# A change to a kernel

A Trainium2 kernel in Tile. Each change is traced through the code before it is run; then its result is given, and at the end why.

## The inputs

From the reference program:

~~~python
D_MODEL = 1024
BATCH = 1
SEQ = 1024
DEPTH = 1
DEC_BATCH = 8
DEC_SEQ = 4
PAST_LEN = 2048
PAGE_SIZE = 128
SSM_WIDTH = D_MODEL // 2
SSM_GROUP = 16
N_SSM_GROUPS = SSM_WIDTH // SSM_GROUP
SSM_STATE = 64
SSM_BLOCK = 128
HEAD_DIM = 64
ATTN_WIDTH = D_MODEL - SSM_WIDTH
N_HEADS = ATTN_WIDTH // HEAD_DIM
N_KV_HEADS = 2
GQA_GROUP = N_HEADS // N_KV_HEADS
Q_WIDTH = N_HEADS * HEAD_DIM
KV_WIDTH = N_KV_HEADS * HEAD_DIM
WINDOW = 128
ROPE_THETA = 500000.0
ROPE_DIM = HEAD_DIM // 4
N_MEM = 256
MEM_HEADS = 4
MEM_HEAD_DIM = D_MODEL // MEM_HEADS
D_FF = 2816
RMS_EPS = 1e-6
IN_WIDTH = SSM_WIDTH + Q_WIDTH + 2 * KV_WIDTH
NEG_INF = -1e30
kernel_name = "hymba_s5_swa_sink_macaron_memory_step"
_first_inputs = setup_inputs
_narrow_inputs = setup_inputs
~~~

The reference program's inputs, by name, type and shape:

~~~text
x_prompt: float32 [1, 1024, 1024]
x_sample: float32 [8, 4, 1024]
state_ssm_re: float32 [8, 32, 64]
state_ssm_im: float32 [8, 32, 64]
cache_swa_k: float32 [8, 128, 2, 64]
cache_swa_v: float32 [8, 128, 2, 64]
cache_mem_k: float32 [8, 256, 4, 256]
cache_mem_v: float32 [8, 256, 4, 256]
mem_prompt: float32 [1, 256, 1024]
ffn1_pre_g: float32 [1024]
ffn1_w_gate: float32 [1024, 2816]
ffn1_w_up: float32 [1024, 2816]
ffn1_w_down: float32 [2816, 1024]
ffn1_post_g: float32 [1024]
mix_pre_g: float32 [1024]
w_in: float32 [1024, 1280]
ssm_a_re: float32 [32, 64]
ssm_a_im: float32 [32, 64]
ssm_log_step: float32 [32]
ssm_b_re: float32 [32, 64, 16]
ssm_b_im: float32 [32, 64, 16]
ssm_c_re: float32 [32, 16, 64]
ssm_c_im: float32 [32, 16, 64]
ssm_d: float32 [512]
ssm_w_glu: float32 [512, 512]
ssm_b_glu: float32 [512]
attn_sinks: float32 [8]
ssm_out_g: float32 [512]
attn_out_g: float32 [512]
w_out: float32 [1024, 1024]
mix_post_g: float32 [1024]
mem_norm_g: float32 [1024]
w_mem_q: float32 [1024, 1024]
w_mem_k: float32 [1024, 1024]
w_mem_v: float32 [1024, 1024]
w_mem_o: float32 [1024, 1024]
xa_pre_g: float32 [1024]
xa_post_g: float32 [1024]
ffn2_pre_g: float32 [1024]
ffn2_w_gate: float32 [1024, 2816]
ffn2_w_up: float32 [1024, 2816]
ffn2_w_down: float32 [2816, 1024]
ffn2_post_g: float32 [1024]
~~~

## The kernel

This version passes the check below. Parts that the changes do not touch are left out, as marked.

~~~python
import math
from contextlib import contextmanager
import concourse.bass as bass
import concourse.tile as tile
from concourse import mybir
F32 = mybir.dt.float32
F32R = mybir.dt.float32r
I32 = mybir.dt.int32
AF = mybir.ActivationFunctionType
ALU = mybir.AluOpType
AX = mybir.AxisListType
PSUM = bass.MemoryType.PSUM
NT = 352
NP = 1024
NTOK = 1056
NH = 22
EPS = 1e-6
ORDER = (2, 0, 1)
P_ATT, P_U, P_SSM, P_SWA, P_MEM, P_GLU = 10000, 20000, 0, 15000, 30000, 25000
LAG = (0, 0, 0, 54, 54, 0, 50)
MAGIC = 12582912.0
PASSES = ((0, 0), (0, 1), (1, 0))
G_FFN1_PRE, G_FFN1_POST, G_MIX_PRE, G_MIX_POST, G_XA_PRE, G_XA_POST, G_FFN2_PRE, G_FFN2_POST, G_MEM, G_CAT = range(10)
SP_W, SP_WS, SP_M, SP_C, SP_CS, SP_COS, SP_SIN, SP_N = 0, 64, 192, 320, 464, 592, 720, 848
def decoder_step(tc, a, o, dbg=None, upto=99):
    nc = tc.nc
    v, sc, gp, pe, sy = nc.vector, nc.scalar, nc.gpsimd, nc.tensor, nc.sync
    dbg = dbg or {}
    def pool(name, side):
        return tc.alloc_tile_pool(name=name, bufs=1, side=side, reuse_waits="tile")
    const = pool("const", "left")
    wp = pool("wp", "left")
    sm = pool("sm", "left")
    pbase = tc.alloc_tile_pool(name="pbase", bufs=1, space=PSUM)
    ps = [tc.alloc_tile_pool(name="psum", bufs=1, space=PSUM)]
# ... lines 36 to 38 left out
    def X(t, shape=(128, 8, NT), dtype=F32R):
        return xp[0].tile(list(shape), dtype, name=f"X{t}", tag=f"X{t}", bufs=2)
    def R(tag, shape, bufs=1, dtype=F32, p=None):
        return (p or rp[0]).tile(list(shape), dtype, name=tag, tag=tag, bufs=bufs)
    def K(i):
        return kp_.tile([128, 2816], F32, name=f"K{i}", tag=f"K{i}", bufs=1)
    def K8(i):
        return K(i).rearrange("p (k n) -> p k n", n=NT)
    def Q(n=NT):
        return sm.tile([128, NT], F32, name="q", tag="q", bufs=3)[:, :n]
    def S(n=NT):
        return sm.tile([128, NT], F32, name="sq", tag="sq", bufs=2)[:, :n]
    def tiny(w=8, tag="ti", bufs=12):
        return sm.tile([128, 8], F32, name=tag, tag=tag, bufs=bufs)[:, :w]
    turn = [ps[0]] * 6
    def bank():
        turn.append(turn.pop(0))
        return turn[-1].tile([128, 512], F32, name="mm", tag="mm", bufs=turn.count(turn[-1]))
    def pbank():
        return pbase.tile([128, 512], F32, name="px", tag="px", bufs=2)
    def wbank(tag, bufs=1):
        return ps[0].tile([128, 512], F32, name=tag, tag=tag, bufs=bufs)
    def at(base):
        tc.cur_priority = base
    @contextmanager
    def later(n):
        here = tc.cur_priority
        tc.cur_priority = here + n
        yield
        tc.cur_priority = here
    def cload(p, name, shape):
        t = p.tile(shape, F32, name="c_" + name)
        sy.dma_start(t, a[name])
        return t
    def scratch(name, shape):
        return tc.dram_tile(shape, F32, name=name)
    def dump(name, t):
        if name in dbg:
            sy.dma_start(dbg[name], t)
    def loadw(src):
        raw = wp.tile([128, 1024], F32, name="raw", tag="raw", bufs=2)
        sy.dma_start(raw, src)
        w = wp.tile([128, 2, 1024], F32R, name="w", tag="w", bufs=6)
        sc.activation(w[:, 0], raw, AF.Copy)
        gp.tensor_sub(w[:, 1], raw, w[:, 0].bitcast(F32))
        return w
    def mm3(p, w, col, x, k, first, last, n=NT):
        for i, (wa, xa) in enumerate(PASSES):
            pe.matmul(p, w[:, wa, col:col + 128], x[xa][:, k, :n],
                      start=first and i == 0, stop=last and i == 2)
    def sqsum(chunks, n=NT, eng=v):
        tot = sm.tile([128, NT], F32, name="tot", tag="tot", bufs=2)[:, :n]
        for i, c in enumerate(chunks):
            if i == 0:
                sc.activation(tot, c, AF.Square)
            else:
                q = S(n)
                sc.activation(q, c, AF.Square)
                eng.tensor_add(tot, tot, q)
        return tot
    def rsqrt(ms, y, t):
        v.tensor_scalar(y.bitcast(I32), ms.bitcast(I32), -0.5, float(0x5F1FFFF9), op0=ALU.mult, op1=ALU.add)
        v.scalar_tensor_tensor(t, y, -0.703952253, y, op0=ALU.mult, op1=ALU.mult)
        v.tensor_mul(t, t, ms)
        v.scalar_tensor_tensor(y, t, 0.703952253 * 2.38924456, y, op0=ALU.add, op1=ALU.mult)
        v.tensor_mul(t, y, y)
        v.tensor_mul(t, t, ms)
        v.tensor_scalar(ms, t, 0.375, -1.25, op0=ALU.mult, op1=ALU.add)
        v.tensor_mul(t, t, ms)
        v.scalar_tensor_tensor(y, t, 1.875, y, op0=ALU.add, op1=ALU.mult)
    def rstd(tot, n=NT, factor=1.0, tag="y", bufs=2, lag=0, cols=None, p=None):
        nb = -(-n // 128)
        nb += n % nb != 0
        w = n // nb
        p = pbank() if p is None else p
        with later(lag):
            for m in range(nb):
                pe.matmul(p[:w, m:m + 1], tot[:, m * w:m * w + w], ones[:, 0:1], start=True, stop=True)
        ms, r, t = tiny(nb), tiny(nb) if cols is None else cols, tiny(nb)
        v.tensor_scalar(ms[:w], p[:w, 0:nb], factor, EPS, op0=ALU.mult, op1=ALU.add)
        rsqrt(ms[:w], r[:w], t[:w])
        with later(lag // 2):
            for m in range(nb):
                pe.matmul(p[:, 8 + m * w:8 + m * w + w], r[:w, m:m + 1].to_broadcast([w, 128]), ident[:w, :w],
                          start=True, stop=True)
        y = sm.tile([128, NT], F32, name=tag, tag=tag, bufs=bufs)[:, :n]
        sc.activation(y, p[:, 8:8 + n], AF.Copy)
        return y
    def split(x, hi, lo, lo_eng):
        sc.activation(hi, x, AF.Copy)
        lo_eng.tensor_sub(lo, x, hi.bitcast(F32))
    def gain(i, k):
        return gains[:, i * 8 + k:i * 8 + k + 1]
    def normed(x, gi, rs, hi, lo):
        t = Q()
        v.scalar_tensor_tensor(t, x, gi, rs, op0=ALU.mult, op1=ALU.mult)
        split(t, hi, lo, gp)
    def halves(t, h, gi):
        hi, lo = X(t), X(t)
        for k in range(8):
            sc.activation(hi[:, k], h[:, k], AF.Copy, scale=gain(gi, k))
            v.scalar_tensor_tensor(lo[:, k], h[:, k], gain(gi, k), hi[:, k].bitcast(F32),
                                   op0=ALU.mult, op1=ALU.subtract)
        return hi, lo
    def pre_rstd(h, lag=0, eng=v):
        return rstd(sqsum([h[:, k] for k in range(8)], eng=eng), tag="rs", bufs=3, lag=lag)
    def prenorm(t, h, gi):
        return halves(t, h, gi) + (pre_rstd(h),)
    def postnorm(y, gi, resid, alone=False):
        rs = rstd(sqsum([y[:, k] for k in range(8)]))
        for k in range(8):
            v.scalar_tensor_tensor(y[:, k], y[:, k], gain(gi, k), rs, op0=ALU.mult, op1=ALU.mult)
            (v if alone and k % 3 == 2 else gp).tensor_add(y[:, k], resid(k), y[:, k])
    def ffn(xn, wg, wu, wd, order, home, finish, filler, ready=None):
        acc = {}
        def gate_up(w, t, h, j):
            pg, pu = bank(), bank()
            for p, ww in ((pg, w[0]), (pu, w[1])):
                for k in range(8):
                    mm3(p[:, :NT], ww, k * 128, xn[t], k, k == 0, k == 7)
            s, u = R("sg", [128, NT], 2), Q()
            v.tensor_mul(s, pg[:, :NT], xn[t][2])
            sc.activation(s, s, AF.Silu)
            v.tensor_mul(u, pu[:, :NT], xn[t][2])
            v.tensor_mul(s, s, u)
            split(s, h[:, j, 0], h[:, j, 1], v)
        def down(w, t, h, first):
            if first:
                acc[t] = K8(home[t])
            for cs in (range(4), range(4, 8)):
                p = {c: bank() for c in cs}
                for j in range(2):
                    for c in cs:
                        for i, (wa, xa) in enumerate(PASSES):
                            pe.matmul(p[c][:, :NT], w[j][:, wa, c * 128:c * 128 + 128], h[:, j, xa],
                                      start=j == 0 and i == 0, stop=j == 1 and i == 2)
                for c in cs:
                    if first:
                        sc.activation(acc[t][:, c], p[c][:, :NT], AF.Copy)
                    else:
                        v.tensor_add(acc[t][:, c], acc[t][:, c], p[c][:, :NT])
        for g in range(NH // 2):
            if g == 0 and ready:
                ws, ds = ready
            else:
                ws = [(loadw(wg[2 * g + j]), loadw(wu[2 * g + j])) for j in range(2)]
                ds = [loadw(wd[2 * g + j]) for j in range(2)]
            hid = {}
            def gu(t):
                hid[t] = R("hid", [128, 2, 2, NT], 3, F32R)
                for j in range(2):
                    gate_up(ws[j], t, hid[t], j)
                    filler()
            last = g == NH // 2 - 1
            for n in (0, 1, 3, 4, 2, 5) if last else (0, 1, 3, 2, 4, 5):
                what, t = "down" if n > 2 else "gu", order[n % 3]
                if what == "gu":
                    gu(t)
                else:
                    down(ds, t, hid[t], g == 0)
                    if last:
                        finish(t, acc[t])
                    else:
                        filler()
    ident = cload(const, "ident", [128, 128])
    gains = cload(const, "gains", [128, 88])
    ones = const.tile([128, 128], F32, name="ones")
    v.memset(ones, 1.0 / 1024)
    unit = const.tile([128, 128], F32, name="unit")
    v.memset(unit, 1.0)
    rho = const.tile([128, 32], F32, name="rho")
    for gi in (G_FFN1_POST, G_FFN2_POST):
        v.tensor_scalar(gains[:, gi * 8:gi * 8 + 8], gains[:, gi * 8:gi * 8 + 8], 0.5, None, op0=ALU.mult)
    spp = [scratch(f"sp{g}", [128, 2, SP_N]) for g in range(16)]
    spd = [spp[g // 2][:, g % 2] for g in range(32)]
    rd = scratch("rd", [128, 256])
    hd = [[scratch(f"h{i}_{t}", [128, 8, NT]) for t in range(3)] for i in range(3)]
    def memory_kv():
        def half():
            return wp.tile([128, 2, 1024], F32R, name="w", tag="w", bufs=6).rearrange(
                "p a (b n) -> p (a b) n", n=256)
        hi, lo = half(), half()
        tot = sm.tile([128, NT], F32, name="tot", tag="tot", bufs=2)[:, :256]
        for f in range(2):
            raw = wp.tile([128, 1024], F32, name="raw", tag="raw", bufs=2).rearrange("p (k n) -> p k n", n=256)
            sy.dma_start(raw, a["memT"][:, 4 * f:4 * f + 4])
            for i in range(4):
                k = 4 * f + i
                sc.activation(hi[:, k], raw[:, i], AF.Copy, scale=gain(G_MEM, k))
                v.scalar_tensor_tensor(lo[:, k], raw[:, i], gain(G_MEM, k), hi[:, k].bitcast(F32),
                                       op0=ALU.mult, op1=ALU.subtract)
                q = tot if k == 0 else S(256)
                sc.activation(q, raw[:, i], AF.Square)
                if k:
                    v.tensor_add(tot, tot, q)
        x = (hi, lo)
        rc = const.tile([128, 2], F32, name="rc")
        rs = rstd(tot, 256, cols=rc)
        for c in range(8):
            w = loadw(a["w_mem_k"][c])
            p = pbank()
            for k in range(8):
                mm3(p[:, :256], w, k * 128, x, k, k == 0, k == 7, 256)
            q = Q(256)
            v.tensor_mul(q, p[:, :256], rs)
            sc.dma_start(o["pmk"][:, c], q)
        for f in range(4):
            p = [pbank(), pbank()]
            for h in range(2):
                w = loadw(a["w_mem_v"][f, h])
                for i in range(4):
                    k = 4 * h + i
                    for m in range(2):
                        for n, (wa, xa) in enumerate(PASSES):
                            pe.matmul(p[m][:, :256], x[xa][:, k, m * 128:m * 128 + 128],
                                      w[:, wa, i * 256:i * 256 + 256], start=k == 0 and n == 0, stop=k == 7 and n == 2)
            for m in range(2):
                q = Q(256)
                v.tensor_scalar(q, p[m][:, :256], rc[:, m:m + 1], None, op0=ALU.mult)
                sc.dma_start(o["pmv"][:, m, f * 256:f * 256 + 256], q)
    def ssm_prep():
        B = K(3)
        pos = [0]
        def take(n):
            r = B[:, pos[0]:pos[0] + n]
            pos[0] += n
            assert pos[0] <= 2816
            return r
        def tt(out, x, y, op=ALU.mult):
            v.tensor_tensor(out, x, y, op)
        def stt(out, x, s, y, op0, op1):
            v.scalar_tensor_tensor(out, x, s, y, op0=op0, op1=op1)
        def ts(out, x, s1, s2=None, op0=ALU.mult, op1=None):
            if s2 is None:
                v.tensor_scalar(out, x, s1, None, op0=op0)
            else:
                v.tensor_scalar(out, x, s1, s2, op0=op0, op1=op1)
# ... lines 276 to 278 left out
        LR = lre.rearrange("p (g j) -> p g j", j=9)
        LI = lim.rearrange("p (g j) -> p g j", j=9)
        tbc, tbs = take(224), take(224)
        TBC = tbc.rearrange("p (k g) -> p k g", g=32)
        TBS = tbs.rearrange("p (k g) -> p k g", g=32)
        cre, cim = take(32), take(32)
        base = pos[0]
        def exp_(x, w):
            k, r, p, xc = w
            ts(xc, x, -87.0, 88.0, ALU.max, ALU.min)
            ts(k, xc, 1.4426950408889634, MAGIC, ALU.mult, ALU.add)
            ts(k, k, -MAGIC, None, ALU.add)
# ... lines 291 to 299 left out
        def phase1():
            sy.dma_start(par, a["ssm_par"])
            w = [take(32) for _ in range(12)]
            dt = exp_(ls, w[0:4])
# ... lines 304 to 319 left out
            S_ = [(-1) ** i / math.factorial(2 * i + 1) for i in range(8)][::-1]
            C_ = [(-1) ** i / math.factorial(2 * i) for i in range(9)][::-1]
# ... lines 322 to 354 left out
            while m < 8:
                br = LR[:, :, m:m + 1].to_broadcast([128, 32, m])
                bi = LI[:, :, m:m + 1].to_broadcast([128, 32, m])
                xr, xi = LR[:, :, 1:m + 1], LI[:, :, 1:m + 1]
                tt(u[:, :, :m], xr, br)
# ... lines 360 to 382 left out
            s0 = take(512)
            sy.dma_start(s0, a["s0"])
            R = s0[:, :256].rearrange("p (g b) -> p g b", b=8)
            Q = s0[:, 256:].rearrange("p (g b) -> p g b", b=8)
            ts(w[0], LI[:, :, 4], s1)
            tt(R, R, LR[:, :, 4:5].to_broadcast([128, 32, 8]))
            tt(Q, Q, w[0][:, :, None].to_broadcast([128, 32, 8]))
            tt(R, R, Q, ALU.subtract)
            sc.dma_start(rd, s0[:, :256])
        def tables(q):
            pos[0] = base
            C = take(512).rearrange("p (g c) -> p g c", c=128)
            Z = take(512).rearrange("p (g c) -> p g c", c=128)
# ... lines 396 to 399 left out
            for k in range(7):
                m = 1 << k
                bc = TBC[:, k, 4 * q:4 * q + 4][:, :, None].to_broadcast([128, 4, m])
                bs = TBS[:, k, 4 * q:4 * q + 4][:, :, None].to_broadcast([128, 4, m])
                tt(u[:, :, :m], C[:, :, :m], bc)
                tt(w[:, :, :m], Z[:, :, :m], bs)
# ... lines 406 to 412 left out
        def groups(q):
            pos[0] = base
            bc = take(256)
            sy.dma_start(bc, a["ssm_bc"][q])
            B1, B2, C1, C2 = (bc[:, 64 * i:64 * i + 64].rearrange("p (g h) -> p g h", h=16) for i in range(4))
            bb, bb2, t64 = (take(64).rearrange("p (g h) -> p g h", h=16) for _ in range(3))
            gs = slice(4 * q, 4 * q + 4)
            cr = cre[:, gs][:, :, None].to_broadcast([128, 4, 16])
            ci = cim[:, gs][:, :, None].to_broadcast([128, 4, 16])
            ts(B2, B2, s1)
            ts(C1, C1, s1)
# ... lines 424 to 434 left out
            def j3(x, n=9):
                return x.rearrange("p (j h) -> p j h", h=16)[:, :n]
            for i in range(4):
                g = 4 * q + i
                def hb(x, n):
                    return x[:, i][:, None, :].to_broadcast([128, n, 16])
                def jb(x, j0, n):
                    return x[:, g, j0:j0 + n][:, :, None].to_broadcast([128, n, 16])
                tt(j3(t1), hb(C1, 9), jb(LR, 0, 9))
                tt(j3(t2), hb(C2, 9), jb(LI, 0, 9))
# ... lines 445 to 450 left out
                tt(wt, t1[:, :128], t2[:, :128], ALU.subtract)
                yield
                p = pbank()
                pe.transpose(p[:, 0:128], wt, ident)
                sc.activation(w8[:, 0:128], p[:, 0:128], AF.Copy)
                sc.activation(w8[:, 128:192], p[:, 0:64], AF.Copy, scale=-1.0)
                kp = sm.tile([128, 256], F32, name="kp", tag="tot", bufs=2)
                gp.memset(kp[:16, 0:128], 0.0)
                p = pbank()
                pe.matmul(p[:16, 0:128], bb[:, i], clx[:, 0:128], start=True, stop=True)
                sc.activation(kp[:16, 128:256], p[:16, 0:128], AF.Copy)
                kd = scratch(f"kp{g}", [16, 256])
                sc.dma_start(kd, kp[:16])
                src = bass.AP(tensor=kd.tensor, offset=kd.offset + 16, ap=[[16, 8], [256, 16], [1, 128]])
                sc.dma_start(spd[g][:, SP_M:SP_M + 128], src)
                sc.dma_start(spd[g][:, SP_W:SP_W + 192], w8[:, 0:192])
                sc.dma_start(spd[g][:, SP_C:SP_C + 272], cx)
                yield
        for _ in range(11):
            yield
        phase1()
        yield
        for q in range(8):
            tables(q)
            yield
            yield
            yield from groups(q)
    mid, marks = {}, {}
    def load_x(i, src):
        x = K8(i)
        for k in range(0, 8, 2):
            sy.dma_start(x[:, k:k + 2], src[:, k:k + 2])
        return x
    def finish1(t, y):
        marks[t] = tc.cur_priority
        x = load_x(3, a["xT"][t])
        postnorm(y, G_FFN1_POST, lambda k: x[:, k])
        sc.dma_start(hd[0][t], y)
        mid[t] = prenorm(t, y, G_MIX_PRE)
    xn, xr, ws, ds = {}, {}, [], []
    def load_pair(j):
        ws.append((loadw(a["wg1"][j]), loadw(a["wu1"][j])))
# ... lines 493 to 514 left out
    def end():
        for p in (rp[0], kp_, xp[0], ps[0], pmm, pbase, sm, wp, const):
            p.release()
# ... lines 518 to 521 left out
    vT = mp.tile([128, NTOK + 128], F32, name="vT")
    mask = cload(mp, "mask", [128, 256])
    sinks = cload(mp, "sinks", [128, 9])
    qT = mp.tile([128, 4, NTOK], F32, name="qT")
    k2, k0 = K(2), K(0)
# ... lines 527 to 530 left out
    def proj(w, t, p=None):
        p = bank() if p is None else p
        for k in range(8):
            mm3(p[:, :NT], w, k * 128, mid[t], k, k == 0, k == 7)
        return p[:, :NT]
    after = tc.cur_priority
# ... lines 537 to 541 left out
    def rope(x, s, rt):
        v.stream_shuffle(s, x, swap)
        gp.tensor_mul(s, s, rt[:, 1])
        v.tensor_mul(x, x, rt[:, 0])
# ... lines 546 to 576 left out
    ps[0] = tc.alloc_tile_pool(name="psw", bufs=1, space=PSUM)
    base = tc.cur_priority
    at(base + P_ATT)
    def softmax_tail(sct, nh, mx, sk, width):
        nm, den, es = (tiny(8, "ta", 16) for _ in range(3))
        v.tensor_scalar(nm[:, :nh], mx[:, :nh], -1.0, None, op0=ALU.mult)
        for h in range(nh):
            sc.activation(sct[:, h], sct[:, h], AF.Exp, bias=nm[:, h:h + 1], scale=1.0, accum_out=den[:, h:h + 1])
        v.tensor_add(es[:, :nh], sk, nm[:, :nh])
        sc.activation(es[:, :nh], es[:, :nh], AF.Exp)
        v.tensor_add(den[:, :nh], den[:, :nh], es[:, :nh])
        v.reciprocal(den[:, :nh], den[:, :nh])
        for h in range(nh):
            v.tensor_scalar(sct[:, h], sct[:, h], den[:, h:h + 1], None, op0=ALU.mult)
# ... lines 591 to 596 left out
    def scores(b, half):
        k0, w = (b - 1) * 128, 256
# ... lines 599 to 603 left out
        qs = slice(b * 128, b * 128 + 128)
# ... lines 605 to 615 left out
        return b, half, st, k0, w, qs
    def combine(b, half, st, k0, w, qs):
        po = wbank("po")
        nb = w // 128
# ... lines 620 to 633 left out
    def attend(blocks):
        held = None
        for b in blocks:
            for half in range(2):
                now = scores(b, half)
                if held:
                    combine(*held)
                held = now
        combine(*held)
# ... lines 643 to 653 left out
    def L(tag, shape, bufs=1):
        return sp_.tile(list(shape), F32, name=tag, tag=tag, bufs=bufs)
# ... lines 656 to 658 left out
    def ssm():
# ... lines 660 to 663 left out
        U, YT, YS = {}, {}, {}
# ... lines 665 to 690 left out
        def advance(j, pr):
# ... lines 692 to 695 left out
            A = p[:, 0:256].rearrange("p (i c) -> p i c", c=128)
# ... lines 697 to 706 left out
            for i in range(2):
                v.tensor_tensor_scan(z[:, i], rho[:, g0 + i:g0 + i + 1].to_broadcast([128, 128]), x[:, i],
                                     0.0, op0=ALU.mult, op1=ALU.add)
            for q, f in zip(zz, (SP_COS, SP_SIN)):
# ... lines 711 to 713 left out
        def emit(j, pr, sp, zz):
            ug, g0 = U[j], 8 * j + 2 * pr
            if pr == 0:
                YT[j] = L("yt", [128, 8, 8, 16])
                YS[j] = L("ys", [8, 4, 8, 16])
            py = wbank("sy")
            for i in range(2):
                g = g0 + i
                ub = ug[:, 2 * pr + i, 128:136]
                pe.matmul(py[:, 384 + 8 * i:392 + 8 * i], sp[:, i, SP_W:SP_W + 128], ub, start=True, stop=True)
                ys = py[:8, 256 + 64 * i:320 + 64 * i]
                pe.matmul(ys, ub, sp[:, i, SP_M + 64:SP_M + 128], start=True, stop=False)
                pe.matmul(ys, s0[:, g * 8:g * 8 + 8], sp[:, i, SP_C + 16:SP_C + 80], start=False, stop=True)
                Y = py[:, i * 128:i * 128 + 128]
                pe.matmul(Y, ug[:, 2 * pr + i, 0:128], sp[:, i, SP_M:SP_M + 128], start=True, stop=False)
                pe.matmul(Y, zz[0][:, i, 0:128], sp[:, i, SP_C + 16:SP_C + 144], start=False, stop=False)
                pe.matmul(Y, zz[1][:, i, 0:128], sp[:, i, SP_CS:SP_CS + 128], start=False, stop=True)
            gs = slice(2 * pr, 2 * pr + 2)
            sc.activation(YT[j][:, :, gs, :].rearrange("p t g h -> p g t h"),
                          py[:, :256].rearrange("p (g t h) -> p g t h", g=2, h=16), AF.Copy)
            sc.activation(YS[j][:, :, gs, :].rearrange("p t g h -> p g t h"),
                          py[:8, 256:384].rearrange("p (g t h) -> p g t h", g=2, h=16), AF.Copy)
            v.tensor_add(s4g[:, g0:g0 + 2], s4g[:, g0:g0 + 2], py[:, 384:400].rearrange("p (g b) -> p g b", b=8))
            for q in range(2):
                v.tensor_copy(fin[:, q, g0:g0 + 2], zz[q][:, :, 128])
        def spread(j):
            u = uT[j // 2][:, j % 2]
            d = gains[:, 80 + j:81 + j]
            for q in range(2):
                p = wbank("su")
                for i in range(4):
                    pe.transpose(p[:, i * 128:i * 128 + 128],
                                 YT[j][:, 4 * q + i].rearrange("p g h -> p (g h)"), ident)
                uu = u[:, 0:NP].rearrange("p (c t) -> p t c", t=8)[:, 4 * q:4 * q + 4]
                v.scalar_tensor_tensor(uu, uu, d, p.rearrange("p (t c) -> p t c", t=4), op0=ALU.mult, op1=ALU.add)
            p = wbank("su")
            for t in range(4):
                pe.transpose(p[:, t * 8:t * 8 + 8], YS[j][:, t].rearrange("p k h -> p (k h)"), ident[:8, :8])
            uu = u[:, NP:NTOK].rearrange("p (b t) -> p t b", t=4)
            v.scalar_tensor_tensor(uu, uu, d, p[:, :32].rearrange("p (t b) -> p t b", t=4), op0=ALU.mult, op1=ALU.add)
        pairs = [(j, pr) for j in range(4) for pr in range(4)]
        gather(0)
        held = advance(0, 0)
        for n, (j, pr) in enumerate(pairs):
            if pr == 2 and j < 3:
                gather(j + 1)
            now = advance(*pairs[n + 1]) if n < 15 else None
            emit(*held)
            held = now
            if pr == 3:
                spread(j)
                if j == 1:
                    sc.activation(uT[0], uT[0], AF.Gelu_apprx_tanh)
        p = wbank("su")
        pe.matmul(p[:, :32], ident, fin[:, 0], start=True, stop=False)
        pe.matmul(p[:, :32], perm, fin[:, 1], start=False, stop=True)
        fo = L("z", [128, 32])
        v.tensor_copy(fo, p[:, :32])
# ... lines 772 to 779 left out
    kc, vc, smask = L("kc", [128, 8, 128]), L("vc", [128, 8, 128]), L("smask", [128, 2, 160])
    sy.dma_start(kc, a["swa_kT"])
    sy.dma_start(vc, a["swa_v"])
    sy.dma_start(smask, a["smask"])
    def swa_sample():
        qb = L("qb", [128, 8, 32])
        gp.memset(qb, 0.0)
        kn = L("kn", [128, 32])
        for g in range(2):
            r = slice(64 * g, 64 * g + 64)
            gp.tensor_copy(qb[r, :, 16 * g:16 * g + 16].rearrange("p b (c t) -> p b c t", c=4),
                           qT[r, :, NP:NTOK].rearrange("p c (b t) -> p b c t", t=4))
            gp.tensor_copy(kn[r], kz[r, g, NP:NTOK])
        p = wbank("ac", 2)
        ps_ = p[:, :320].rearrange("p (f s) -> p f s", f=2)
        for b in range(8):
            r = slice(32 * (b % 4), 32 * (b % 4) + 32)
            pe.matmul(ps_[r, b // 4, 0:128], qb[:, b], kc[:, b], start=True, stop=True,
                      tile_position=(0, 32 * (b % 4)))
        for b in range(8):
            r = slice(32 * (b % 4), 32 * (b % 4) + 32)
            pe.matmul(ps_[r, b // 4, 128:160], qb[:, b], kn, start=True, stop=True,
                      tile_position=(0, 32 * (b % 4)))
        st, mx = L("sst", [128, 2, 160]), tiny(8, "ta", 16)
        for f in range(2):
            v.tensor_tensor_reduce(out=st[:, f], in0=ps_[:, f], in1=smask[:, f], scale=0.125,
                                   scalar=sinks[:, 8:9], op0=ALU.add, op1=ALU.max, accum_out=mx[:, f:f + 1])
        softmax_tail(st, 2, mx, sinks[:, 8:9].to_broadcast([128, 2]), 160)
        p1, p2 = wbank("ac", 2), wbank("po")
        for f in range(2):
            pe.transpose(p1[:, f * 128:f * 128 + 128], st[:, f, 0:128], ident)
            pe.transpose(p2[:32, f * 128:f * 128 + 128], st[:, f, 128:160], ident)
        t1, t2 = L("t1", [128, 256]), L("t2", [128, 256])
        v.tensor_copy(t1, p1[:, :256])
        v.tensor_copy(t2[:32], p2[:32, :256])
        p = wbank("ac", 2)
        for b in range(8):
            f, r4 = b // 4, 32 * (b % 4)
            r = slice(r4, r4 + 32)
            pe.matmul(p[r, f * 128:f * 128 + 128], t1[:, f * 128 + r4:f * 128 + r4 + 32], vc[:, b],
                      start=True, stop=False, tile_position=(0, r4))
            pe.matmul(p[r, f * 128:f * 128 + 128], t2[:32, f * 128 + r4:f * 128 + r4 + 32], vT[:32, NTOK:NTOK + 128],
                      start=False, stop=True, tile_position=(0, r4))
        ot = L("t1", [128, 256])
        v.tensor_copy(ot, p[:, :256])
        p = wbank("ac", 2)
        for f in range(2):
            pe.transpose(p[:, f * 128:f * 128 + 128], ot[:, f * 128:f * 128 + 128], ident)
        for f in range(2):
            for g in range(2):
# ... lines 830 to 834 left out
    def arm(t):
        arms[t] = rstd(sqsum([qT[:, c, t * NT:(t + 1) * NT] for c in range(4)]), factor=2.0, tag="rs", bufs=3,
                       p=wbank("ac", 2))
    swa_sample()
    arm(2)
# ... lines 840 to 849 left out
    ps[0] = tc.alloc_tile_pool(name="psum2", bufs=1, space=PSUM)
    pmm = ps[0]
    ps[0] = tc.alloc_tile_pool(name="psg", bufs=1, space=PSUM)
# ... lines 853 to 856 left out
    def cat(t, f):
        cols = slice(t * NT, (t + 1) * NT)
        return [qT[:, c, cols] for c in range(4)] if f else [uT[j // 2][:, j % 2, cols] for j in range(4)]
    def cat_norm(t, f, rs):
        for n, x in enumerate(cat(t, f)):
            k = 4 * f + n
            q = Q()
            v.scalar_tensor_tensor(q, x, gain(G_CAT, k), rs, op0=ALU.mult, op1=ALU.mult)
            split(q, mixed[t][0][:, k], mixed[t][1][:, k], v if n % 2 else gp)
    for t in ORDER:
        gl[t] = X(t)
        for i in range(2):
            g = uT[i][:, :, t * NT:(t + 1) * NT]
            if i:
                sc.activation(g, g, AF.Gelu_apprx_tanh)
            split(g, gl[t][:, 2 * i:2 * i + 2], gl[t][:, 4 + 2 * i:6 + 2 * i], gp if i else v)
    def glu(t):
        ch = cat(t, 0)
        for c in range(4):
            p = pbank()
            for k in range(4):
                for i, (wa, xa) in enumerate(PASSES):
                    o0 = ((c % 2) * 4 + k) * 128
                    pe.matmul(p[:, :NT], wgl[c // 2][:, wa, o0:o0 + 128], gl[t][:, 4 * xa + k],
                              start=k == 0 and i == 0, stop=k == 3 and i == 2)
            q = S()
            sc.activation(q, p[:, :NT], AF.Sigmoid, bias=gains[:, 84 + c:85 + c])
            (gp if c % 2 else v).tensor_mul(ch[c], ch[c], q)
        dump(f"ysm{t}", uT[0][:, :, t * NT:(t + 1) * NT])
        mixed[t] = (X(t), X(t))
# ... lines 887 to 897 left out
    ys = [2, 3]
    def project(src, xs, order, done, before=lambda t: None, filler=lambda: None, ks=range(8)):
        res = [loadw(src[c]) for c in range(4)]
        for t in order:
            before(t)
            ys.append(ys.pop(0))
            y = K8(ys[-1])
            for c in range(8):
                w = res[c] if c < 4 else loadw(src[c])
                p = bank()
                for k in ks:
# ... lines 909 to 911 left out
                else:
                    sc.activation(y[:, c], p[:, :NT], AF.Copy)
                filler()
            done(t, y)
    def resid(src):
        def get(k):
            hcs.append(hcs.pop(0))
            x = hcs[-1]
            sy.dma_start(x, src[:, k])
            return x
        return get
    xa, cx, xn = {}, {}, {}
    def after_out(t, y):
        postnorm(y, G_MIX_POST, resid(hd[0][t]))
        sc.dma_start(hd[1][t], y)
        xa[t] = prenorm(t, y, G_XA_PRE)
    k0, k1 = K(0), K(1)
    mk = k0[:, :2048].rearrange("p (k m) -> p k m", k=8)
    pts = [k0[:, 2048:2560].rearrange("p (m i q) -> p m i q", m=2, i=2),
           R("PT", [128, 2, 2, 128])]
    mv = k1[:, :2048].rearrange("p (m n) -> p m n", m=2)
# ... lines 933 to 935 left out
    ps[0] = tc.alloc_tile_pool(name="psx", bufs=1, space=PSUM)
    turn[:] = [pmm] * 2
    sy.dma_start(mk, o["pmk"])
    sy.dma_start(mv, o["pmv"])
    def mem_prompt(t, qx):
        hi, lo = cx[t]
        n = NT if t < 2 else NP - 2 * NT
        for hp in range(2):
            for c0 in range(0, n, 128):
                bs = min(128, n - c0)
                p = wbank("cs", 2)
                for i in range(2):
                    for d in range(2):
                        k = 2 * (2 * hp + i) + d
                        pe.matmul(p[:bs, i * 256:i * 256 + 256], qx[:, k, c0:c0 + bs], mk[:, k],
                                  start=d == 0, stop=d == 1)
                nm, den = tiny(2, "ta", 16), tiny(2, "ta", 16)
                v.tensor_reduce(nm[:bs], p[:bs].rearrange("p (i m) -> p i m", i=2), AX.X, ALU.max, negate=True)
                v.tensor_scalar(nm[:bs], nm[:bs], 1.0 / 16, None, op0=ALU.mult)
                e = R("P", [128, 2, 256], 2)
                for i in range(2):
                    sc.activation(e[:bs, i], p[:bs, i * 256:i * 256 + 256], AF.Exp, bias=nm[:bs, i:i + 1],
                                  scale=1.0 / 16, accum_out=den[:bs, i:i + 1])
                v.reciprocal(den[:bs], den[:bs])
                for i in range(2):
                    v.tensor_scalar(e[:bs, i], e[:bs, i], den[:bs, i:i + 1], None, op0=ALU.mult)
                p = wbank("cs", 2)
                p4 = p.rearrange("p (m i q) -> p m i q", m=2, i=2)
                for m in range(2):
                    for i in range(2):
                        pe.transpose(p4[:, m, i, :bs], e[:bs, i, m * 128:m * 128 + 128], ident[:bs, :bs])
                pts.append(pts.pop(0))
                pt = pts[-1]
                v.tensor_copy(pt[:, :, :, :bs], p4[:, :, :, :bs])
                p = wbank("cv").rearrange("p (k q) -> p k q", k=4)
                for i in range(2):
                    for d in range(2):
                        k = 2 * (2 * hp + i) + d
                        for m in range(2):
                            pe.matmul(p[:, 2 * i + d, :bs], mv[:, m, k * 128:k * 128 + 128], pt[:, m, i, :bs],
                                      start=m == 0, stop=m == 1)
                ks, cs = slice(4 * hp, 4 * hp + 4), slice(c0, c0 + bs)
                sc.activation(hi[:, ks, cs], p[:, :, :bs], AF.Copy)
                v.tensor_sub(lo[:, ks, cs], p[:, :, :bs], hi[:, ks, cs].bitcast(F32))
    def mem_sample(qx):
        hi, lo = cx[2]
        c0 = NP - 2 * NT
        qs = k0[:, 2560:2816].rearrange("p (k n) -> p k n", k=8)
        v.tensor_copy(qs, qx[:, :, c0:NT])
        yield
        def sweep(src, dst, x):
            for b in range(8):
                m = R("kv", [128, 2, 4, 256], 2)
                for i in range(2):
                    sy.dma_start(m[:, i], src[b, i])
                for h in range(4):
                    for n in range(2):
                        for i in range(2):
                            pe.matmul(dst(n, h, b), m[:, i, h, n * 128:n * 128 + 128], x(i, h, b),
                                      start=i == 0, stop=i == 1)
                    if h % 2:
                        yield
        p = wbank("sw")
        pv = p[:, 0:256].rearrange("p (n b h t) -> p n h b t", n=2, h=4, t=4)
        yield from sweep(a["mem_kT"], lambda n, h, b: pv[:, n, h, b], lambda i, h, b: qs[:, 2 * h + i, 4 * b:4 * b + 4])
        e = Q(256).rearrange("p (m k) -> p m k", m=2)
        v.tensor_copy(e.rearrange("p m k -> p (m k)"), p[:, 0:256])
        p = wbank("sw")
        for m in range(2):
            pe.transpose(p[:, m * 128:m * 128 + 128], e[:, m], ident)
        p = p[:, 0:256]
        nm, den = tiny(1, "tq", 2), tiny(1, "tq", 2)
        v.tensor_reduce(nm, p, AX.X, ALU.max, negate=True)
        v.tensor_scalar(nm, nm, 1.0 / 16, None, op0=ALU.mult)
        e = Q(256).rearrange("p (m k) -> p m k", m=2)
        sc.activation(e.rearrange("p m k -> p (m k)"), p, AF.Exp, bias=nm, scale=1.0 / 16, accum_out=den)
        v.reciprocal(den, den)
        v.tensor_scalar(e, e, den, None, op0=ALU.mult)
        p = wbank("sw")
        for m in range(2):
            pe.transpose(p[:, m * 128:m * 128 + 128], e[:, m], ident)
        ev = qs.rearrange("p k n -> p (k n)").rearrange("p (m b h t) -> p m h b t", m=2, h=4, t=4)
        v.tensor_copy(qs.rearrange("p k n -> p (k n)"), p[:, 0:256])
        p = wbank("sw")[:, 0:256].rearrange("p (k n) -> p k n", k=8)
        yield from sweep(a["mem_v"], lambda n, h, b: p[:, 2 * h + n, 4 * b:4 * b + 4], lambda i, h, b: ev[:, i, h, b])
        sc.activation(hi[:, :, c0:NT], p, AF.Copy)
        v.tensor_sub(lo[:, :, c0:NT], p, hi[:, :, c0:NT].bitcast(F32))
    sample = []
    def step():
        for g in sample:
            next(g, None)
    def after_q(t, y):
        cx[t] = (X(t), X(t))
        if t == 2:
            sample.append(mem_sample(y))
            step()
        mem_prompt(t, y)
    project(a["w_mem_q"], xa, ORDER, after_q, filler=step)
    def drain(t):
        while t == 2 and next(sample[0], 0) is None:
            pass
    def after_o(t, y):
        postnorm(y, G_XA_POST, resid(hd[1][t]))
        sc.dma_start(hd[2][t], y)
        xn[t] = prenorm(t, y, G_FFN2_PRE)
    project(a["w_mem_o"], cx, (0, 1, 2), after_o, drain, step)
    ps[0].release()
    ps[0] = tc.alloc_tile_pool(name="psf", bufs=1, space=PSUM)
    turn[:] = [pmm] * 2 + [ps[0]] * 4
    rp[0].release()
    rp[0] = pool("f2", "right")
    def finish2(t, y):
        x = load_x(2, hd[2][t])
        postnorm(y, G_FFN2_POST, lambda k: x[:, k], t == 2)
        for k in range(0, 8, 2):
            sc.dma_start(o["yT"][t, :, k:k + 2], y[:, k:k + 2])
    ffn(xn, a["wg2"], a["wu2"], a["wd2"], (0, 1, 2), (0, 1, 3), finish2, lambda: None)
    return end()
def _layout(i):
    import numpy as np
    c = np.ascontiguousarray
    f = np.float32
    def wl(w, m=128):
        k, n = w.shape
        return c(w.reshape(k // 128, 128, n // m, m).transpose(2, 1, 0, 3).reshape(n // m, 128, k // 128 * m))
    def vec(x):
        return x.reshape(-1, 128).T
    heads = [4 * g + cc for cc in range(4) for g in range(2)]
    hcols = np.concatenate([np.arange(h * 64, h * 64 + 64) for h in heads])
    x = np.concatenate([i["x_prompt"].reshape(1024, 1024), i["x_sample"].reshape(32, 1024)], 0)
    d = {"xT": c(x.reshape(3, NT, 8, 128).transpose(0, 3, 2, 1))}
    d["ident"] = np.eye(128, dtype=f)
    d["gains"] = c(np.concatenate(
        [vec(i[n]) for n in ("ffn1_pre_g", "ffn1_post_g", "mix_pre_g", "mix_post_g", "xa_pre_g", "xa_post_g",
# ... lines 1070 to 1082 left out
    def rows2(re, im):
        return np.concatenate([re, im], 0)
    ar, ai = i["ssm_a_re"].T, i["ssm_a_im"].T
    ls = np.broadcast_to(i["ssm_log_step"][None, :], (128, 32))
    sign = np.concatenate([np.ones((64, 1), f), -np.ones((64, 1), f)], 0)
    d["ssm_par"] = c(np.concatenate([rows2(ar, ar), rows2(ai, ai), ls, sign], 1))
    br, bi = (i[n].transpose(1, 0, 2) for n in ("ssm_b_re", "ssm_b_im"))
# ... lines 1090 to 1099 left out
    pos = np.concatenate([np.arange(1024), np.tile(2048 + np.arange(4), 8)]).astype(f)
# ... lines 1101 to 1126 left out
    d["swa_kn"], d["swa_vn"] = c(ck[:, 4:]), c(cv[:, 4:])
    d["mem_kT"] = c(i["cache_mem_k"].reshape(8, 256, 4, 2, 128).transpose(0, 3, 4, 2, 1))
    d["mem_v"] = i["cache_mem_v"].reshape(8, 2, 128, 4, 256)
    return d
_OUTS = {"yT": (3, 128, 8, NT), "p_state": (128, 32), "s_state": (128, 256), "pk": (128, 160), "pv": (128, 160),
         "pmk": (128, 8, 256), "pmv": (128, 2, 1024), "skc": (8, 124, 128), "svc": (8, 124, 128)}
def _unlay(r):
# ... lines 1134 to 1138 left out
    def new(n):
        return r[n][:, 128:].T.reshape(8, 4, 2, 64)
    return (c(y[:1024].reshape(1, 1024, 1024)), c(y[1024:].reshape(8, 4, 1024)),
            c(ps[0][None]), c(ps[1][None]),
            c(r["pk"][:, :128].T.reshape(1, 128, 2, 64)), c(r["pv"][:, :128].T.reshape(1, 128, 2, 64)),
            c(r["pmk"].transpose(2, 1, 0).reshape(1, 256, 4, 256)),
            c(r["pmv"].transpose(1, 0, 2).reshape(1, 256, 4, 256)),
            c(ss[0]), c(ss[1]),
            np.concatenate([r["skc"].reshape(8, 124, 2, 64), new("pk")], 1),
            np.concatenate([r["svc"].reshape(8, 124, 2, 64), new("pv")], 1))
def kernel(**inputs):
    import numpy as np
    import concourse.bacc as bacc
    from concourse.bass_utils import run_bass_kernel_spmd
    arrays = _layout({n: np.asarray(x) for n, x in inputs.items()})
    nc = bacc.Bacc("TRN2", target_bir_lowering=False, num_devices=1)
    a = {n: nc.dram_tensor(n, x.shape, F32, kind="ExternalInput").ap() for n, x in arrays.items()}
    o = {n: nc.dram_tensor("o_" + n, s, F32, kind="ExternalOutput").ap() for n, s in _OUTS.items()}
    with tile.TileContext(nc, schedule_with_timeline_sim=True) as tc:
        decoder_step(tc, a, o)
    r = run_bass_kernel_spmd(nc, [{n: x for n, x in arrays.items()}], core_ids=[0]).results[0]
    return _unlay({n: r["o_" + n] for n in _OUTS})
~~~

## The check

Each version is built for the chip and then run in the instruction-level simulator with its race detector on. The run must end, and the outputs must be finite and agree with the reference within bounds. A version can fail by a data race, a semaphore race, a deadlock, NaN or inf, wrong values, a read of memory that it has not written, or a refusal by the build. The simulator fills memory that was never written with NaN and refuses most reads of bytes that still belong to an earlier tile. Tile gives a tile its slot at its first write; tiles of one tag take their slots in the order in which the code first writes them, while other ready work may be reordered; a deadlock over slots is found when the kernel is built. The race detector takes semaphore waits and drains, with what follows from them, as order. Queue order serves between TensorE's matmuls and transposes, except in the row-tile case below; on another engine it does not order a compute instruction's write after an earlier compute instruction's read, whatever the distance. It also counts as data races, when nothing orders them, two engines on one PSUM bank and 32-partition quadrant, reads included; two matmuls from different row tiles of one tiling mode into one bank and quadrant; and two Pool instructions in which different Q7 cores both read or both write the same 16 partitions, the cores being counted from each operand's start partition. A wait on an engine's compute instruction covers its earlier compute instructions. Most reads of SBUF or PSUM bytes last written under another tensor's name are refused, padding included.

## Change 1, to the kernel above

~~~diff
--- before.py
+++ after.py
@@ -108,18 +108,18 @@
         v.scalar_tensor_tensor(y, t, 1.875, y, op0=ALU.add, op1=ALU.mult)
     def rstd(tot, n=NT, factor=1.0, tag="y", bufs=2, lag=0, cols=None, p=None):
         nb = -(-n // 128)
-        nb += n % nb != 0
-        w = n // nb
+        w = -(-n // nb)
+        ws = [min(w, n - m * w) for m in range(nb)]
         p = pbank() if p is None else p
         with later(lag):
-            for m in range(nb):
-                pe.matmul(p[:w, m:m + 1], tot[:, m * w:m * w + w], ones[:, 0:1], start=True, stop=True)
+            for m, b in enumerate(ws):
+                pe.matmul(p[:b, m:m + 1], tot[:, m * w:m * w + b], ones[:, 0:1], start=True, stop=True)
         ms, r, t = tiny(nb), tiny(nb) if cols is None else cols, tiny(nb)
         v.tensor_scalar(ms[:w], p[:w, 0:nb], factor, EPS, op0=ALU.mult, op1=ALU.add)
         rsqrt(ms[:w], r[:w], t[:w])
         with later(lag // 2):
-            for m in range(nb):
-                pe.matmul(p[:, 8 + m * w:8 + m * w + w], r[:w, m:m + 1].to_broadcast([w, 128]), ident[:w, :w],
+            for m, b in enumerate(ws):
+                pe.matmul(p[:, 8 + m * w:8 + m * w + b], r[:b, m:m + 1].to_broadcast([b, 128]), ident[:b, :b],
                           start=True, stop=True)
         y = sm.tile([128, NT], F32, name=tag, tag=tag, bufs=bufs)[:, :n]
         sc.activation(y, p[:, 8:8 + n], AF.Copy)
@@ -980,29 +980,26 @@
     def mem_sample(qx):
         hi, lo = cx[2]
         c0 = NP - 2 * NT
-        qs = k0[:, 2560:2816].rearrange("p (k n) -> p k n", k=8)
-        v.tensor_copy(qs, qx[:, :, c0:NT])
+        def spread(src):
+            z = R("qz", [128, 1056], 2)
+            gp.memset(z, 0.0)
+            for h in range(4):
+                v.tensor_copy(z[:, h * 256:h * 256 + 288].rearrange("p (b x) -> p b x", x=36)[:, :, 0:4],
+                              src[:, h].rearrange("p (b t) -> p b t", t=4))
+            return z[:, 0:1024].rearrange("p (h b c) -> p h b c", h=4, c=32)
+        def sweep(p, src, z):
+            for d in range(2):
+                for b in range(8):
+                    m = R("kv", [128, 4, 256], 2)
+                    sy.dma_start(m, src[b, d])
+                    for h in range(4):
+                        pe.matmul(p[32 * h:32 * h + 32, 0:256], z[d][:, h, b], m[:, h],
+                                  start=d == 0 and b == 0, stop=d == 1 and b == 7, tile_position=(0, 32 * h))
+                    yield
+        z = [spread(qx[:, d::2, c0:NT]) for d in range(2)]
         yield
-        def sweep(src, dst, x):
-            for b in range(8):
-                m = R("kv", [128, 2, 4, 256], 2)
-                for i in range(2):
-                    sy.dma_start(m[:, i], src[b, i])
-                for h in range(4):
-                    for n in range(2):
-                        for i in range(2):
-                            pe.matmul(dst(n, h, b), m[:, i, h, n * 128:n * 128 + 128], x(i, h, b),
-                                      start=i == 0, stop=i == 1)
-                    if h % 2:
-                        yield
         p = wbank("sw")
-        pv = p[:, 0:256].rearrange("p (n b h t) -> p n h b t", n=2, h=4, t=4)
-        yield from sweep(a["mem_kT"], lambda n, h, b: pv[:, n, h, b], lambda i, h, b: qs[:, 2 * h + i, 4 * b:4 * b + 4])
-        e = Q(256).rearrange("p (m k) -> p m k", m=2)
-        v.tensor_copy(e.rearrange("p m k -> p (m k)"), p[:, 0:256])
-        p = wbank("sw")
-        for m in range(2):
-            pe.transpose(p[:, m * 128:m * 128 + 128], e[:, m], ident)
+        yield from sweep(p, a["mem_kT"], z)
         p = p[:, 0:256]
         nm, den = tiny(1, "tq", 2), tiny(1, "tq", 2)
         v.tensor_reduce(nm, p, AX.X, ALU.max, negate=True)
@@ -1014,12 +1011,18 @@
         p = wbank("sw")
         for m in range(2):
             pe.transpose(p[:, m * 128:m * 128 + 128], e[:, m], ident)
-        ev = qs.rearrange("p k n -> p (k n)").rearrange("p (m b h t) -> p m h b t", m=2, h=4, t=4)
-        v.tensor_copy(qs.rearrange("p k n -> p (k n)"), p[:, 0:256])
-        p = wbank("sw")[:, 0:256].rearrange("p (k n) -> p k n", k=8)
-        yield from sweep(a["mem_v"], lambda n, h, b: p[:, 2 * h + n, 4 * b:4 * b + 4], lambda i, h, b: ev[:, i, h, b])
-        sc.activation(hi[:, :, c0:NT], p, AF.Copy)
-        v.tensor_sub(lo[:, :, c0:NT], p, hi[:, :, c0:NT].bitcast(F32))
+        z = [spread(p[:, m * 128:m * 128 + 128].rearrange("p (h c) -> p h c", h=4)) for m in range(2)]
+        p = wbank("sw")
+        yield from sweep(p, a["mem_v"], z)
+        e = Q(256).rearrange("p (m k) -> p m k", m=2)
+        v.tensor_copy(e.rearrange("p m k -> p (m k)"), p[:, 0:256])
+        p = wbank("sw")
+        for d in range(2):
+            pe.transpose(p[:, d * 128:d * 128 + 128], e[:, d], ident)
+        for d in range(2):
+            s = p[:, d * 128:d * 128 + 128].rearrange("p (h c) -> p h c", h=4)
+            sc.activation(hi[:, d::2, c0:NT], s, AF.Copy)
+            v.tensor_sub(lo[:, d::2, c0:NT], s, hi[:, d::2, c0:NT].bitcast(F32))
     sample = []
     def step():
         for g in sample:
~~~

### Trace

1. Hunks in order.
   - `rstd`, sizes: `w = -(-n // nb)` and a list `ws` replace the divisor adjustment and the uniform width.
   - `rstd`, first matmul loop: writes `p[:b, m:m + 1]` from `tot` columns. `p` is PSUM tag `px` (2 slots), or a bank passed in, such as `ac`.
   - `rstd`, second matmul loop: reads `r[:b, m:m + 1]` and `ident[:b, :b]`, and writes `p[:, 8 + m * w:...]`.
   - `mem_sample`, head: `qs` in `k0` goes. `spread` with new tag `qz` (2 slots, [128, 1056]) comes in. `kv` shrinks to [128, 4, 256]. `sweep` now puts queries on the stationary side with `tile_position=(0, 32 * h)`, in tag `sw`.
   - `mem_sample`, score part: the copy and transposes before the softmax go.
   - `mem_sample`, value part: `spread` from PSUM, a sweep, a copy to `Q`, two transposes, then writes of `hi` and `lo` at `d::2`.

2. `rstd` sizes for the callers.
   - For `n=256` (memory_kv), nb = 2, w = 128 and ws = [128, 128]. Nothing changes from before.
   - For `n=352`, nb = 3. The old line `nb += n % nb != 0` made it 4, because 352 % 3 = 1, giving w = 88 and 4 × 88 = 352 exactly. The new w = ceil(352/3) = 118, and ws = [118, 118, min(118, 352 − 236)] = [118, 118, 116].

3. First loop at n = 352.
   - m=0 reads tot[0:118] and writes p[0:118, 0]. m=1 reads tot[118:236] and writes p[0:118, 1]. m=2 reads tot[236:352] and writes p[0:116, 2].
   - All 352 columns are read once and none is out of bounds.
   - Column 2 on partitions 116 and 117 gets no write from this loop.

4. Question: does something read those two words? The next line is `v.tensor_scalar(ms[:w], p[:w, 0:nb], factor, EPS, ...)` with w = 118 and nb = 3. It reads p[0:118, 0:3], which includes p[116:118, 2].
   - A possible writer is the second loop. It writes only columns 8 and up, and it comes later because it depends on `r`.
   - Another possible writer is the matmul itself on inactive partitions. The Trainium skill's PSUM page says that on the inactive partitions of a written quadrant the bit is set and the data is left untouched, so the quadrant rounding of 116 to 128 brings no data.
   - The tile `p` is fresh, for example from `pbank()`, or from `wbank("ac", 2)` in `arm`, and no memset precedes it. Nothing writes these bytes under this tile's name.

5. What the bytes hold. In a `px` slot used for the first time they are never-written memory, filled with NaN. In a reused `px` slot they are what an earlier tile left. An example is `pe.transpose(p[:, 0:128], wt, ident)` in ssm_prep, which covers all partitions of column 2. Those bytes still belong to the earlier tensor, and such a read is refused. Either way the VectorE read covers bytes its own tile does not own.

6. Does the garbage reach an output?
   - `rsqrt(ms[:w], r[:w], t[:w])` carries it into ms, r and t at [116:118, 2]. The second loop takes `r[:b, m:m + 1]` with b = 116 at m = 2, so those rows are skipped.
   - The broadcast writes columns 8:126, 126:244 and 244:360, and the activation reads `p[:, 8:8 + n]` = 8:360, fully written.
   - The values of `y` are therefore right, and the fault is the read itself. The simulator objects to the read, not to its use.

7. When it is met: every `rstd` with default n hits it, starting with the first FFN's pre-norm (`pre_rstd`) and `postnorm`. No schedule avoids this, since the missing write does not exist.

8. `spread` indices. The copy for h writes h·256 + 36b + t for b = 0..7, t = 0..3. This equals h·256 + 32b + (4b + t), so block (h, b) holds its four queries in columns 4b..4b+3.
   - The slice for h = 3 is 768:1056, inside 1056, and its last written element is 768 + 255 = 1023. The other columns stay zero from `gp.memset(z, 0.0)`.
   - The view [0:1024] is fully written before the PE reads it. GPSIMD touches only SBUF, and the PSUM source in the second use is read by VectorE, which is allowed.

9. `sweep`. Per (d, b) there are four matmuls, h = 0..3, into partitions 32h..32h+31 and columns 0:256 of one `sw` bank.
   - Start is at d=0, b=0 in each quadrant, and stop at d=1, b=7. The zero region is per bank and quadrant, so h=1's start does not clear h=0's bits.
   - All use row tile 0, so the row-tile conflict does not arise. The stationary is [128, 32] and the moving [128, 256], both F32.
   - The zero columns for other b add exact zeros. Row 32h + 4b + t ends with the right scores.
   - The layouts fit: `mem_kT` is [b, d, 128, h, key], and `mem_v` is [b, m, 128, h, 256].

10. Tail and slots.
   - After the value sweep, rows are (h, c) and columns the 256 head dims. The transpose puts (d, h, c) on the free axis, and `hi[:, d::2, c0:NT]` addresses chunk 2h + d, matching the old order.
   - The four `qz` tiles are written in pairs. The second pair is made after the key sweep's matmuls are issued, so two slots suffice.
   - Each sweep yields 16 times, as before. The `sw` tiles each finish with their readers before the next is first written.
   - Space: `kv` saves 2 × 4096 = 8192 B and `qz` adds 2 × 4224 = 8448 B, net +256 B. The pool total cannot be formed from the printed lines.

11. Weighing. The memory_sample rewrite traces clean. The fault in `rstd` is certain on every schedule and met in the first FFN: p[116:118, 2] is read with no write under that tile. The forecast is a refused read of unwritten or stale PSUM. A NaN report from the same bytes is the nearest alternative.

Verdict before the run: it reads memory that it has not written, or goes out of bounds (chance of passing: 4 in 100).

### Result

The version read memory that it had not written, or went out of bounds.

~~~text
RuntimeError: Attempt to read data for psum tensor px_189 (id: 1) accessed memory that's partially uninitialized
~~~

## Trying a fix

Step 4 already names the fault, with steps 3 and 5. The message's psum tensor `px_189` is a `px` tile from `pbank()`; its unwritten part is `p[116:118, 2]`, inside the read `p[:w, 0:nb]` with w = 118 and nb = 3.

~~~diff
--- before.py
+++ after.py
@@ -110,15 +110,15 @@
         nb = -(-n // 128)
         w = -(-n // nb)
-        ws = [min(w, n - m * w) for m in range(nb)]
+        starts = [min(m * w, n - w) for m in range(nb)]
         p = pbank() if p is None else p
         with later(lag):
-            for m, b in enumerate(ws):
-                pe.matmul(p[:b, m:m + 1], tot[:, m * w:m * w + b], ones[:, 0:1], start=True, stop=True)
+            for m, c in enumerate(starts):
+                pe.matmul(p[:w, m:m + 1], tot[:, c:c + w], ones[:, 0:1], start=True, stop=True)
         ms, r, t = tiny(nb), tiny(nb) if cols is None else cols, tiny(nb)
         v.tensor_scalar(ms[:w], p[:w, 0:nb], factor, EPS, op0=ALU.mult, op1=ALU.add)
         rsqrt(ms[:w], r[:w], t[:w])
         with later(lag // 2):
-            for m, b in enumerate(ws):
-                pe.matmul(p[:, 8 + m * w:8 + m * w + b], r[:b, m:m + 1].to_broadcast([b, 128]), ident[:b, :b],
+            for m, c in enumerate(starts):
+                pe.matmul(p[:, 8 + c:8 + c + w], r[:w, m:m + 1].to_broadcast([w, 128]), ident[:w, :w],
                           start=True, stop=True)
         y = sm.tile([128, NT], F32, name=tag, tag=tag, bufs=bufs)[:, :n]
~~~

The blocks start at 0, 118 and 234, each 118 wide, so `p[0:118, 0:3]` is fully written and three blocks remain. Columns 234 and 235 are computed twice from the same `tot` data; the broadcasts overwrite them with equal values in TensorE queue order. For n = 256 the starts stay 0 and 128. No tile grows, and the build already passed. The remaining risk is a fault in the rewritten `mem_sample` that the early stop hid, though its indices and quadrant groups trace clean. Chance of passing: 88 in 100.

The patched version passed the check.

The run confirms that the three overlapping blocks leave no unwritten word under the read, and that the rest of change 1, `mem_sample` included, passes beside them; the patched version was not run on a chip. The patch cures the fault and keeps three blocks. It gives up only the shorter last one, so two columns are computed twice. The run does not test either `rstd` loop alone.

## Why change 1 failed

The rule that decides is that a VectorE read of unwritten bytes is refused; it comes from the check. The Trainium skill's PSUM page adds that a matmul leaves the data on inactive partitions untouched. Before the change, four equal pieces of 88 rows filled every partition that the full-width read took.

On a chip, by the code, the two stray words stay in their own partitions through `rsqrt`, since the skill's VectorE page describes lanes without a cross-lane path. The broadcast for m = 2 skips those rows, so they never reach `y`.

The trace in hindsight. The cause was reached: step 4 decided it, with the counts of steps 2 and 3, and these hold. Step 7's "starting with the first FFN's pre-norm" rests on left-out caller lines, and the message does not name the caller. The message is not the NaN report that step 11 names as the nearest alternative. The `mem_sample` rewrite, cleared in steps 8 to 10, is unchanged in the patched version and passes the simulator there.

To carry over. When an even split of a length becomes equal pieces with a shorter last one, compare the rows each piece writes with the full-width read that follows, here 116 against `p[:w, 0:nb]`.
